# A change to a kernel

A Trainium2 kernel in raw Bass. Each change is traced through the code before it is run; then its result is given, and at the end why.

## The inputs

From the reference program:

~~~python
D_MODEL = 1024
BATCH = 1
SEQ = 2048
DEPTH = 1
DEC_BATCH = 8
DEC_SEQ = 8
PAST_LEN = 16384
PAGE_SIZE = 128
D_MIX = D_MODEL
HEAD_DIM = 64
W_CONV = D_MIX // 4
W_GMLP = D_MIX // 2
W_POOL = D_MIX - W_CONV - W_GMLP
N_GMLP_HEADS = W_GMLP // HEAD_DIM
POOL_WINDOWS = (2, 4, 8, 16)
N_POOL_GROUPS = len(POOL_WINDOWS)
POOL_GROUP_DIM = W_POOL // N_POOL_GROUPS
CONV_WIDTH = 3
CONV_BUF = CONV_WIDTH - 1
POOL_BUF = max(POOL_WINDOWS) - 1
CHUNK = 128
D_FF = 4 * D_MODEL
D_IN_PROJ = 3 * W_CONV + 2 * W_GMLP + W_POOL
DEEPNORM_ALPHA = (2.0 * DEPTH) ** 0.25
DEEPNORM_BETA = (8.0 * DEPTH) ** -0.25
LN_EPS = 1e-5
kernel_name = "hymba_conv_gmlp_pool_deepnorm_adaln_step"
_drawn_inputs = setup_inputs
def setup_inputs(seed: int = 0) -> dict:
    key = jax.random.key(seed)
    ks = jax.random.split(key, 24)
    def nrm(k, shape, scale=1.0):
        return jax.random.normal(k, shape, jnp.float32) * scale
    return {
        "x_prompt": nrm(ks[0], (BATCH, SEQ, D_MODEL)),
        "x_sample": nrm(ks[1], (DEC_BATCH, DEC_SEQ, D_MODEL)),
        "c_prompt": nrm(ks[2], (BATCH, D_MODEL)),
        "c_sample": nrm(ks[3], (DEC_BATCH, D_MODEL)),
        "state_conv": nrm(ks[4], (DEPTH, DEC_BATCH, CONV_BUF, W_CONV)),
        "state_pool": nrm(ks[5], (DEPTH, DEC_BATCH, POOL_BUF, W_POOL)),
        "w_ada": nrm(ks[6], (DEPTH, D_MODEL, 6 * D_MODEL), 0.5 * D_MODEL ** -0.5),
        "b_ada": nrm(ks[7], (DEPTH, 6 * D_MODEL), 0.01),
        "w_in": nrm(ks[8], (DEPTH, D_MODEL, D_IN_PROJ), D_MODEL ** -0.5),
        "conv_w": nrm(ks[9], (DEPTH, CONV_WIDTH, W_CONV), CONV_WIDTH ** -0.5),
        "sgu_g": 1.0 + nrm(ks[10], (DEPTH, W_GMLP), 0.1),
        "sgu_b": nrm(ks[11], (DEPTH, W_GMLP), 0.01),
        "w_s": nrm(ks[12], (DEPTH, N_GMLP_HEADS, CHUNK, CHUNK), CHUNK ** -0.5),
        "b_s": 1.0 + nrm(ks[13], (DEPTH, N_GMLP_HEADS, CHUNK), 0.1),
        "pool_w": nrm(ks[14], (DEPTH, N_POOL_GROUPS, POOL_GROUP_DIM, POOL_GROUP_DIM), POOL_GROUP_DIM ** -0.5),
        "pool_scale": 1.0 + nrm(ks[15], (DEPTH, W_POOL), 0.1),
        "w_out": nrm(ks[16], (DEPTH, D_MIX, D_MODEL), DEEPNORM_BETA * D_MIX ** -0.5),
        "ln1_g": 1.0 + nrm(ks[17], (DEPTH, D_MODEL), 0.1),
        "ln1_b": nrm(ks[18], (DEPTH, D_MODEL), 0.01),
        "w_up": nrm(ks[19], (DEPTH, D_MODEL, D_FF), D_MODEL ** -0.5),
        "w_down": nrm(ks[20], (DEPTH, D_FF, D_MODEL), DEEPNORM_BETA * D_FF ** -0.5),
        "ln2_g": 1.0 + nrm(ks[21], (DEPTH, D_MODEL), 0.1),
        "ln2_b": nrm(ks[22], (DEPTH, D_MODEL), 0.01),
    }
def setup_inputs(seed=0):
    import zlib
    import numpy as np
    out = dict(_drawn_inputs(seed))
    spreads = {}
    factors = {'b_ada': 3.207,
     'sgu_b': 5.525,
     'b_s': 4.395,
     'pool_scale': 8.0,
     'ln1_b': 5.796,
     'ln2_b': 5.699}
    for name, (base, spread) in spreads.items():
        noise = np.random.default_rng([zlib.crc32(name.encode()), seed]).standard_normal(out[name].shape)
        drawn = base * np.exp(spread * noise) if base else spread * noise
        out[name] = __import__('jax').numpy.asarray(drawn.astype(out[name].dtype))
    for name, factor in factors.items():
        out[name] = (out[name] * factor).astype(out[name].dtype)
    return out
~~~

## The kernel

This version passes the check below. Parts that the changes do not touch are left out, as marked.

~~~python
from contextlib import ExitStack
import concourse.bass as bass
from concourse import mybir
F32 = mybir.dt.float32
F32R = mybir.dt.float32r
I32 = mybir.dt.int32
ACT = mybir.ActivationFunctionType
ALU = mybir.AluOpType
P = 128
D = 1024
KD = D // P
SEQ = 2048
GT = 512
SUPERS = SEQ // GT
NB, DT = 8, 8
ST = NB * DT
W_CONV, W_GMLP, W_POOL = 256, 512, 256
FF = 4 * D
HEADS = 8
HALF = D // 2
COL_B, COL_C, COL_X = 0, W_CONV, 2 * W_CONV
COL_U = 3 * W_CONV
COL_V = COL_U + W_GMLP
COL_P = COL_V + W_GMLP
CONV_BUF, POOL_BUF = 2, 15
# ... lines 26 to 29 left out
SH1, SC1, G1, SH2, SC2, G2 = range(6)
# ... lines 31 to 33 left out
SLAB_FM, SLAB_O = 4, 16
# ... lines 35 to 94 left out
N_FM = 12
# ... lines 96 to 101 left out
V_BANK = [4, 5, 6, 7, 3]
N_ADA = 24
ADA_COLS = 6 * D // N_ADA
ADA_FIRST = 2 * D // ADA_COLS
# ... lines 106 to 118 left out
TAB_ROWS = [6 * KD, KD, KD, W_GMLP // P, W_POOL // P, 3 * W_CONV // P]
TAB = [sum(TAB_ROWS[0:i]) for i in range(len(TAB_ROWS) + 1)]
# ... lines 121 to 144 left out
def set_banks(e, t):
    if e < SUPERS:
        return [2 * (t % 2), 2 * (t % 2) + 1]
    return [2, 3] if e == SUPERS else [1, 3]
# ... lines 149 to 157 left out
def mixer_stages(s, vector):
    nt, first = tiles_of(s), s == 0
# ... lines 160 to 169 left out
    if first:
        out, u = [], ADA_FIRST
        for x in a:
            out.append(x)
            if x[0] == "F":
                for _ in range(2 if x[1] < 4 else 1):
                    out.append(("A", u))
                    u += 1
                if x[1] == 0:
# ... lines 179 to 186 stand in the diff
    ctx = ExitStack()
    with ctx:
        ctx.enter_context(nc.allow_non_contiguous_dma(reason="small tables turned by the DMA, once"))
        def sb(name, shape, dt=F32):
            return ctx.enter_context(nc.sbuf_tensor(name, shape, dt))
        def sem(name):
            return ctx.enter_context(nc.semaphore(name))
# ... lines 194 to 197 left out
        def at(phase, name, shape, dt=F32):
# ... lines 199 to 212 left out
        g1row = at("mixer", "g1row", [P, D])
        xs = at("mixer", "xs", [P, 2, D])
        siluT = at("mixer", "siluT", [P, KD, 32])
# ... lines 216 to 218 left out
        rows = at("mlp", "rows", [P, 3, D])
# ... lines 220 to 222 left out
        hA = sb("hA", [P, 2, KD, GT + ST], F32R)
        mix0 = (nc.sbuf_base + 31) // 32 * 32
        sb("mix_place", [P, 2 * KD * (GT + ST)])
        mix = nc.alloc_sbuf_tensor_at("mix", [P, 2, KD, GT + ST], F32R, offset=mix0)
        hid_a = nc.alloc_sbuf_tensor_at("hid_a", [P, 2, 2, PRODUCTS, Q], F32R, offset=mix0)
# ... lines 228 to 236 stand in the diff
        modT = sb("modT", [P, 6 * KD, 1 + NB])
        scale2 = sb("scale2", [P, KD, 1 + NB])
        bias2 = sb("bias2", [P, KD, 1 + NB])
        gs = sb("gs", [P, D])
        htmp = sb("htmp", [P, 2, GT + ST])
# ... lines 242 to 245 left out
        zstate = sb("zstate", [P, 2, NB * CONV_BUF])
        pstate = sb("pstate", [P, 2, NB * POOL_BUF])
        st = sb("st", [P, 5, 2, 6])
        sel = sb("sel", [P, 1 + NB])
        tabs = sb("tabs", [P, TAB[-1]])
# ... lines 251 to 255 left out
        ps = ctx.enter_context(nc.psum_tensor("ps", [P, 8, 512], F32))
# ... lines 257 to 265 left out
        pp_ = scratch(POOL_BUF + GT)
        psm = scratch(NB * (POOL_BUF + DT)).rearrange("p (b n) -> p b n", b=NB)
        bufA = scratch(GT + ST)
# ... lines 269 to 275 stand in the diff
        def last_sum(j):
            return more_sums[:, j // 2 % 2, HALF * (j % 2):HALF * (j % 2) + HALF]
        sample_sums = pair_sums[:, :, :].rearrange("p k n -> p (k n)")
        sums_of = [lambda i: acc[:, 4, HALF * i:HALF * i + HALF],
# ... lines 280 to 282 left out
                   lambda i: acc[:, i, HALF:], lambda i: acc[:, i, 0:HALF]]
        STATES = [(o_conv_p[0, 0], CONV_BUF, 0), (o_conv_s[0].rearrange("b r c -> (b r) c"), NB * CONV_BUF, 1),
                  (o_pool_p[0, 0], POOL_BUF, 2), (o_pool_s[0].rearrange("b r c -> (b r) c"), NB * POOL_BUF, 3)]
# ... lines 286 to 295 stand in the diff
        ada_tr = sem("ada_tr")
        ada_T = sem("ada_T")
        ada_rows_in = [sem(f"ada_rows_in{i}") for i in range(2)]
# ... lines 299 to 317 stand in the diff
        s_chain = sem("s_chain")
# ... lines 319 to 322 left out
        stage_in = [sem(f"stage_in{i}") for i in range(2)]
# ... lines 324 to 328 left out
        xt_tr = sem("xt_tr")
        x_tmp = sem("x_tmp")
        x_split = sem("x_split")
# ... lines 332 to 338 left out
        fm_evac = sem("fm_evac")
# ... lines 340 to 347 left out
        n_stored = sem("n_stored")
# ... lines 349 to 419 left out
        def n_rows(s, t):
            return x_norm[s * GT + P * t:s * GT + P * t + rows_of(t), :]
        block = ctx.enter_context(nc.Block())
        @block.sync
        def _(sp):
            def ada_weights(u):
                if u >= 6:
                    sp.wait_ge(ada_mm, 4 * (u - 5 if u < ADA_FIRST else u - 1))
                sp.dma_start(ada_buffer(u), w_ada[u].rearrange("p (k n) -> p k n", k=KD)
                             ).then_inc(ada_in[u % 8], 16)
            def ada_rows_load(u):
                if is_gate(u):
                    if gate_turn(u) == 0:
                        sp.wait_ge(s_ident, 1)
# ... lines 434 to 437 left out
            def ada_rows_out(u):
                if is_gate(u):
                    sp.wait_ge(ada_T, u + 1)
                    sp.dma_start(mod_rows[:, ada_col(u):ada_col(u) + ADA_COLS], ada_rows(u)
                                 ).then_inc(ada_out[u // 2 % 2], 16)
            def ada_piece(u):
# ... lines 444 to 472 stand in the diff
                                 prep[0:DT, 1, :].rearrange("p (h i) -> p h i", h=HEADS)[:, :, 0:DT]
                                 ).then_inc(s_corner, 16)
            def slab(g, free=True):
# ... lines 476 to 478 left out
                if g < MLP0:
                    n = g % MIX_SLABS
                    dst, src = raw[:, slot, :], w_in[n] if n < SLAB_O else w_out[n - SLAB_O]
                else:
# ... lines 483 to 485 left out
                    if kind == "U":
                        src = w_up[4 * k + i]
                    elif kind == "P":
                        src = w_down_v[:, 4 * k + i, :]
                    elif B >= T1:
                        src = w_mix[B - T1, k]
                    else:
                        dst = dst.rearrange("p (q n) -> p q n", q=2)
                        col = HALF if B == B22 else 0
                        src = w_pair_v[:, k, :, 0 if B == B11 else 1, col:col + HALF]
                sp.dma_start(dst, src).then_inc(raw_loaded[slot], 16)
# ... lines 497 to 501 left out
            def weight_mix(g):
# ... lines 503 to 510 left out
                for c, (after, buf) in enumerate(MIX_JOBS):
                    turn = [x for _, x in MIX_JOBS[0:c]].count(buf)
                    b, q, cols = mix_view(c)
                    if g == after:
# ... lines 515 to 521 stand in the diff
                            sp.dma_start(mix_buf[buf][:, HALF * i:HALF * i + HALF].rearrange("p (d n) -> p d n", d=2),
                                         w_pair_v[:, b, q, i, :].rearrange("p (d n) -> p d n", d=2)[:, :, cols]
# ... lines 524 to 532 stand in the diff
            def load_residual(s):
                for t in range(4):
                    sp.dma_start(xt[:, t, :], x_prompt[0, s * GT + P * t:s * GT + P * t + P, :]
                                 ).then_inc(x_loaded[t], 16)
            def load_gs(which):
                for b in range(NB):
                    sp.dma_start(gs[DT * b:DT * b + DT, :],
                                 bcast(mod_rows[1 + b, which * D:which * D + D], DT)).then_inc(gs_loaded, 16)
            def store_n(s):
                for t in range(tiles_of(s)):
# ... lines 543 to 546 left out
                    sp.dma_start(n_rows(s, t), xt[0:rows_of(t), t, :]).then_inc(n_stored, 16)
            def store_y(s, t):
# ... lines 549 to 555 left out
                    dst = y_prompt[0, s * GT + P * t:s * GT + P * t + P, :]
# ... lines 557 to 576 stand in the diff
                             ).then_inc(gate_in, 16)
# ... lines 578 to 582 left out
            sp.wait_ge(x_split, 8)
            sp.dma_start(g1row[:, 0:W_GMLP], bcast(sgu_b[0], P)).then_inc(bias_in, 16)
# ... lines 585 to 598 left out
            sp.wait_ge(ada_mm, 4 * N_ADA)
# ... lines 600 to 602 left out
            for i in range(2):
                sp.wait_ge(ada_out[i], 16 * (N_ADA - ADA_FIRST) // 4)
            sp.dma_start(g1row[:, :], bcast(mod_rows[0, G1 * D:G1 * D + D], P)).then_inc(g1_loaded, 16)
# ... lines 606 to 608 left out
            for s in range(1, SUPERS):
                for n in range(MIX_SLABS):
# ... lines 611 to 613 left out
                    if n == 13:
# ... lines 615 to 621 stand in the diff
                            sp.dma_start(xs[0:ST, 1, W_GMLP * i:W_GMLP * i + W_GMLP], bcast(row[0], ST)
# ... lines 623 to 634 left out
            def next_n(s, t):
# ... lines 636 to 643 left out
                sp.dma_start(next_rows[t], n_rows(s + 1, t)).then_inc(n_stage, 16)
            def load_n(s, t):
# ... lines 646 to 649 left out
                sp.dma_start(xt[0:rows_of(t), t, :], n_rows(s, t)).then_inc(n_in[t], 16)
            def load_ln(g, b):
                sp.dma_start(rows[:, LN_G, :], bcast(g[0], P)).then_inc(rows_loaded, 16)
                sp.dma_start(rows[:, LN_B, :], bcast(b[0], P)).then_inc(rows_loaded, 16)
            for n, (kind, b, i) in enumerate(MLP_ORDER):
# ... lines 655 to 658 left out
                if s == 0:
                    if (r, i) == (1, 2):
                        store_n(SUPERS - 1)
                    if (r, i) == (2, 1):
                        sp.wait_ge(n_stored, 64 * SUPERS + 16)
# ... lines 664 to 666 left out
                    if (r, i) == (2, 3):
                        sp.wait_ge(st_rows, 8)
                        for dst, k, q in STATES:
                            sp.dma_start(dst, gs[0:k, 2 * P * q:2 * P * q + 2 * P]).then_inc(st_stored, 16)
# ... lines 671 to 700 left out
        def _(pool):
# ... lines 702 to 707 left out
            step(pool.memset(gs[:, 2 * ADA_COLS:], 0.0))
            step(pool.memset(ident[:, :], 0.0))
            pool.affine_select(out=ident[:, :], in_=ident[:, :], compare_op=ALU.not_equal, fill=1.0,
# ... lines 711 to 717 stand in the diff
                q, c = 64 * (g % 2), g // 2
# ... lines 719 to 732 left out
            v = prep[0:ST, 0, 2 * P:2 * P + HEADS * ST].rearrange("p (h i) -> p h i", h=HEADS)
            step(pool.affine_select(out=wsS[0:ST, :, :], in_=v, compare_op=ALU.is_ge, fill=0.0,
                                    base=0, pattern=[[0, HEADS], [1, ST]], channel_multiplier=-1))
# ... lines 736 to 741 stand in the diff
            def gate_acc(s, t):
# ... lines 743 to 791 left out
            for n, t in enumerate((3, 2, 1)):
                pool.wait_ge(x_scaled, n + 2)
                for h in range(2):
# ... lines 795 to 799 left out
                    pool.tensor_tensor(xt[:, t, cols], xt[:, t, cols], last_sum(j), ALU.add).then_inc(last_added, 1)
            for n, t in enumerate((3, 4)):
# ... lines 802 to 809 stand in the diff
                    return
# ... lines 811 to 817 left out
            def ada_turned(u):
                act.wait_ge(ada_tr, u + 1)
                bank = 1 + 2 * (u % 2)
                if is_gate(u):
                    act.activation(ada_rows(u), ps[0:1 + NB, bank, 0:ADA_COLS], ACT.Copy).then_inc(ada_T, 1)
# ... lines 823 to 826 left out
                for q in range(2):
                    ins = act.activation(modT[:, k + q, :], ps[:, bank, (1 + NB) * q:(1 + NB) * (q + 1)],
# ... lines 829 to 860 stand in the diff
                act.wait_ge(v_stats, count)
                act.activation(v_place(t, tiles_of(s)), ps[0:rows_of(t), V_BANK[t], :], ACT.Identity,
                               bias=ln_now[2][0:rows_of(t), t:t + 1],
                               scale=ln_now[1][0:rows_of(t), t:t + 1]).then_inc(v_norm, 1)
            def o_normal(s, t):
                act.wait_ge(o_stats, s + 1)
                act.activation(xt[:, t, :], xt[:, t, :], ACT.Identity, bias=ln_end[2][:, t:t + 1],
                               scale=ln_end[1][:, t:t + 1]).then_inc(xn_act, 1)
# ... lines 869 to 896 left out
            def high_sample(f):
                act.activation(sample_hid(f, 0), htmp[:, f % 2, GT:], ACT.Copy).then_inc(sample_hi, 1)
# ... lines 899 to 916 left out
            def n_features(e, k):
# ... lines 918 to 923 left out
                act.activation(hA[:, 0, k, 0:GT], x, ACT.Copy).then_inc(n_high, 1)
            def end_normal(t, count):
                act.wait_ge(e_stats, count)
                r = rows_of(t)
                act.activation(xt[0:r, t, :], xt[0:r, t, :], ACT.Identity, bias=ln_end[2][0:r, t:t + 1],
                               scale=ln_end[1][0:r, t:t + 1]).then_inc(e_norm, 1)
# ... lines 930 to 941 left out
            for s in range(SUPERS):
                nt, g0 = tiles_of(s), MIX_SLABS * s
                for n in range(MIX_SLABS):
# ... lines 945 to 960 left out
                    if n == 4 and s == 0:
                        for t in range(4):
# ... lines 963 to 969 stand in the diff
                s = b // BLOCKS
# ... lines 971 to 1000 left out
            for t in (0, 3, 2, 1):
                act.activation(xt[:, t, :], xt[:, t, :], ACT.Copy, scale=ALPHA).then_inc(x_scaled, 1)
# ... lines 1003 to 1014 left out
        def _(pe):
# ... lines 1016 to 1019 left out
            def ada_product(u):
# ... lines 1021 to 1028 stand in the diff
                    ins = pe.matmul(ps[q:q + 32, 1 + 2 * (u % 2), 0:ADA_COLS], siluT[:, k, :], buf[:, k, :],
                                    start=(k < 4), stop=(k >= 4))
                    if k >= 4:
                        ins.then_inc(ada_mm, 1)
            def ada_turn(u):
# ... lines 1034 to 1041 left out
                else:
                    for q in range(2):
# ... lines 1044 to 1079 stand in the diff
                        ins = mm3(ps[0:r, V_BANK[t], :], hA[:, 0, k, tokens(t)], hA[:, 1, k, tokens(t)],
                                  W[:, n, 0, 512 * kk:512 * kk + 512], W[:, n, 1, 512 * kk:512 * kk + 512],
                                  k == 0, k == KD - 1)
# ... lines 1083 to 1098 stand in the diff
            for n in range(3):
                ada_product(2 * n + 2)
# ... lines 1101 to 1115 stand in the diff
                w = W[:, g % SLOTS, :, :].rearrange("p l (k n) -> p l k n", k=KD)
                for c, (a, b) in enumerate(chunks(nt)):
# ... lines 1118 to 1128 left out
                            first = ins
                return first, ins
# ... lines 1131 to 1144 stand in the diff
                ins.then_inc(xt_tr, 1)
            def mixer(s):
# ... lines 1147 to 1150 left out
                for stage in mixer_stages(s, False):
                    if stage[0] == "F":
                        f = stage[1]
                        turns = fm_turns(nt, first)
                        if f >= turns:
                            pe.wait_ge(fm_evac, s * N_FM + f - turns + 1)
# ... lines 1157 to 1163 left out
                    elif stage[0] == "B":
                        pe.wait_ge(s_prep, 2)
                        pe.wait_ge(bias_in, 16)
                        pe.wait_ge(fm_evac, 1)
# ... lines 1168 to 1190 left out
                def o_product(h, q, t):
                    r = rows_of(t)
                    for kk, k in enumerate(O_PAIRS[q]):
                        ins = mm3(ps[0:r, o_bank(h, t, nt), :], mix[:, 0, k, tokens(t)], mix[:, 1, k, tokens(t)],
# ... lines 1195 to 1202 stand in the diff
                        pe.wait_ge(lo_done, g0 + n + 1)
                        if h == 0:
# ... lines 1205 to 1207 left out
                        for t in range(nt):
                            if h == 0 and q == 0 and t >= 3:
                                pe.wait_ge(mix_ready, 8 * s + 3 + t)
                            if h == 1 and q == 0:
                                if nt == 4:
                                    pe.wait_ge(x_split, 8 * (s + 1) + (6 if t < 2 else 8))
# ... lines 1214 to 1217 left out
                                if t == nt - 1:
                                    ins.then_inc(slab_used, 1)
# ... lines 1220 to 1230 stand in the diff
                mixer(s)
            def up(b, i):
# ... lines 1233 to 1235 left out
                if f == 0:
                    pe.wait_ge(x_split, KD * (SUPERS + 1))
                w = W[:, g % SLOTS, :, :].rearrange("p l (k n) -> p l k n", k=KD)
                for c, (lo, hi) in enumerate(chunks(nt)):
# ... lines 1240 to 1250 left out
                    for k in range(KD):
                        if begins and s and c == 0:
                            pe.wait_ge(x_split, KD * (SUPERS + s) + k + 1)
# ... lines 1254 to 1355 left out
        def _(dve):
# ... lines 1357 to 1362 left out
            def do(ins):
                step(ins)
                sync()
            def signal(ins, sem_, value):
                ins.then_inc(sem_, 1)
                dve.wait_ge(sem_, value)
            def tables_turned():
                dve.wait_ge(s_ident, 1)
# ... lines 1371 to 1378 stand in the diff
                                         None, ALU.add), s_biasT, 1)
            def second_modulation():
                dve.wait_ge(ada_T, N_ADA)
# ... lines 1382 to 1422 left out
            def split(hi, lo, x):
                do(dve.tensor_copy(hi, x))
                return dve.tensor_tensor(lo, x, hi, ALU.subtract)
            def modulate_sample(o, src, mul, add):
# ... lines 1427 to 1437 stand in the diff
                x = acc[:, 0, 0:KD * ST].rearrange("p (k n) -> p k n", k=KD)
                signal(split(hA[:, 0, :, GT:GT + ST], hA[:, 1, :, GT:GT + ST], x), xs_split, 1)
# ... lines 1440 to 1453 left out
            def x0_feature(k):
                dve.wait_ge(x_tmp, k + 1)
                signal(split(hA[:, 0, k, 0:GT], hA[:, 1, k, 0:GT], htmp[:, k % 2, 0:GT]), x_split, k + 1)
            def x_tile(e, t):
                for half in range(2):
                    n = 8 * e + 2 * t + half + 1
                    dve.wait_ge(x_tmp, n)
# ... lines 1461 to 1466 stand in the diff
                o = gs[0:ST, 0:W_GMLP]
                do(dve.tensor_tensor(o, v_rows1[0:ST, :], xs[0:ST, 1, 0:W_GMLP], ALU.mult))
                signal(dve.tensor_tensor(o, o, xs[0:ST, 1, W_GMLP:], ALU.add), v_rows, 1)
            def sgu_tile(s, t, count):
                dve.wait_ge(sgu_done, 8 * s + 2 * count)
                r = rows_of(t)
                for pair in range(4):
                    src, dst = ps[:, V_BANK[t], r * pair:r * pair + r], sg[:, pair, tokens(t)]
                    table = gate_tab[:, pair, 0:r]
                    if t == 4:
                        src = src.rearrange("p (b i) -> p b i", b=NB)
# ... lines 1478 to 1488 left out
            def copy_pieces(s, f, nt, bank, prompt, sample, other=None):
                ps_ = pieces(bank, nt)
                for n, (src, a) in enumerate(ps_):
# ... lines 1492 to 1495 left out
                    else:
                        src = src.rearrange("p (b i) -> p b i", b=NB)
# ... lines 1498 to 1500 left out
                    if n == len(ps_) - 1:
                        ins.then_inc(fm_evac, 1)
# ... lines 1503 to 1542 left out
            def pool_fm(s, nt, f, bank):
# ... lines 1544 to 1557 left out
                for z, cut, n, d, shape in seqs:
                    L = POOL_BUF + n
                    A, B = shape(bufA), shape(bufB)
# ... lines 1561 to 1613 left out
            def mixer(s):
# ... lines 1615 to 1631 left out
                for stage in mixer_stages(s, True):
# ... lines 1633 to 1644 left out
                    elif stage[0] == "E":
                        second_modulation()
# ... lines 1647 to 1654 stand in the diff
                dve.wait_ge(g1_loaded, 16)
# ... lines 1656 to 1662 left out
                for t in range(2, nt):
# ... lines 1664 to 1674 stand in the diff
            x0_sample()
            dve.wait_ge(s_prep, 2)
# ... lines 1677 to 1885 left out
            for n, t in enumerate((2, 1, 0)):
                x = xt[:, t, :].rearrange("p (h n) -> p h n", h=2)
# ... lines 1888 to 1895 stand in the diff
def slabs(w, parts):
    tiles = w[0].reshape(-1, P, w.shape[2])
    out = [tiles[ks, :, cols].transpose(1, 0, 2).reshape(P, -1) for ks, cols in parts]
    return out
def kernel(**inputs):
# ... lines 1901 to 1904 left out
    parts = {"w_in": [(slice(2 * n, 2 * n + 2), slice(COL_V, COL_V + W_GMLP)) for n in range(SLAB_FM)]
             + [(every, slice(c, c + P)) for c in FM_COLS],
# ... lines 1907 to 1913 stand in the diff
        a = np.ascontiguousarray(inputs[name])
        arrays[f"in_{name}"] = a
        args.append(nc.dram_tensor(f"in_{name}", a.shape, mybir.dt.from_np(a.dtype), kind="ExternalInput").ap())
    for i, shape in enumerate(_OUTS):
# ... lines 1918 to 1924 left out
~~~

## The check

Each version is built for the chip and then run in the instruction-level simulator with its race detector on. The run must end, and the outputs must be finite and agree with the reference within bounds. A version can fail by a data race, a semaphore race, a deadlock, NaN or inf, wrong values, a read of memory that it has not written, or a refusal by the build. The simulator fills memory that was never written with NaN and refuses most reads of bytes that still belong to an earlier tile.

## Change 1, to the kernel above

~~~diff
--- before.py
+++ after.py
@@ -179,8 +179,8 @@
                     out.append(("B", 0))
         a = out + [("E", u - 1)]
     return [x for x in a if not (vector and x[0] == "A")]
-def decoder_layer_kernel(nc, x_prompt, x_sample, c_prompt, c_sample, state_conv, state_pool,
-                         w_ada, b_ada, w_in, conv_w, sgu_g, sgu_b, w_s, b_s, pool_w, pool_scale,
+def decoder_layer_kernel(nc, x_prompt, x_sample, x_turned, xs_turned, c_turned, conv_turned, pool_turned,
+                         tables, w_ada, b_ada, w_in, sgu_g, sgu_b, w_s, b_s, pool_w,
                          w_out, ln1_g, ln1_b, w_up, w_down, ln2_g, ln2_b,
                          y_prompt, y_sample, o_conv_p, o_pool_p, o_conv_s, o_pool_s, o_v_s,
                          mod_rows, x_norm, w_mix):
@@ -228,9 +228,8 @@
         hid_s = nc.alloc_sbuf_tensor_at("hid_s", [P, 2, 6, 2 * ST], F32R, offset=mix0 + 16 * PRODUCTS * Q)
         sum_s = nc.alloc_sbuf_tensor_at("sum_s", [P, ST], F32, offset=mix0 + 16 * PRODUCTS * Q + 96 * ST)
         ada_early = nc.alloc_sbuf_tensor_at("ada_early", [P, 2, KD, ADA_COLS], F32, offset=mix0)
-        w_s_rows = nc.alloc_sbuf_tensor_at("w_s_rows", [P, D], F32, offset=mix0 + 16 * D)
         prep = nc.alloc_sbuf_tensor_at("prep", [P, 2, D], F32, offset=mix0 + 20 * D)
-        c_rows = nc.alloc_sbuf_tensor_at("c_rows", [P, D], F32, offset=mix0 + 28 * D)
+        c_feat = nc.alloc_sbuf_tensor_at("c_feat", [P, KD * (1 + NB)], F32, offset=mix0 + 28 * D)
         xt = sb("xt", [P, 5, D])
         acc = sb("acc", [P, 5, D])
         ident = sb("ident", [P, P])
@@ -269,7 +268,7 @@
         bufB = scratch(GT + ST)
         zlast = scratch(2 * (CONV_BUF + NB * CONV_BUF)).rearrange("p (c n) -> p c n", c=2)
         plast = scratch(2 * (POOL_BUF + NB * POOL_BUF)).rearrange("p (c n) -> p c n", c=2)
-        x0_tile = [acc[:, 4, :], xs[:, 1, :], g1row[:, :], xs[:, 0, :]]
+        x0_chunk = [acc[:, 4, :], xs[:, 1, :], g1row[:, :], xs[:, 0, :]]
         fold = pstate[:, 0, 0:ST]
         next_rows = [gs[:, :], xt[:, 4, :], rows[:, LN_G, :], rows[:, LN_B, :]]
         mix_buf = [xt[:, 4, :], gs[:, :]]
@@ -286,10 +285,9 @@
         s_c = sem("s_c")
         s_pre = sem("s_pre")
         s_tab = sem("s_tab")
-        s_tT = sem("s_tT")
         gate_in = sem("gate_in")
         xs_in = sem("xs_in")
-        x0_loaded = sem("x0_loaded")
+        x0_in = [sem(f"x0_in{j}") for j in range(4)]
         ada_in = [sem(f"ada_in{i}") for i in range(8)]
         ada_mm = sem("ada_mm")
         ada_row = sem("ada_row")
@@ -299,19 +297,15 @@
         ada_out = [sem(f"ada_out{i}") for i in range(2)]
         s_biasT = sem("s_biasT")
         s_sel = sem("s_sel")
-        x0_tr = sem("x0_tr")
         s_mod2 = sem("s_mod2")
         s_corner = sem("s_corner")
         s_fence = sem("s_fence")
-        s_cT = sem("s_cT")
         s_ident = sem("s_ident")
         xs_split = sem("xs_split")
-        xs_tr = sem("xs_tr")
         s_silu = sem("s_silu")
-        s_prepe = sem("s_prepe")
         s_prep = sem("s_prep")
         s_pool0 = sem("s_pool0")
-        s_pret = sem("s_pret")
+        s_ws = sem("s_ws")
         bias_in = sem("bias_in")
         bias_done = sem("bias_done")
         bias_kept = sem("bias_kept")
@@ -444,29 +438,14 @@
                 ada_weights(u)
                 ada_rows_out(u - 3)
                 ada_rows_load(u)
-            def x0_load(t):
-                sp.dma_start(x0_tile[t], x_prompt[0, P * t:P * t + P, :]).then_inc(x0_loaded, 16)
-            sp.dma_start(c_rows[0:1, :], c_prompt).then_inc(s_c, 16)
-            sp.dma_start(c_rows[1:1 + NB, :], c_sample).then_inc(s_c, 16)
-            tables = [b_ada[0].rearrange("(q p) -> q p", p=P), ln1_g[0].rearrange("(q p) -> q p", p=P),
-                      ln1_b[0].rearrange("(q p) -> q p", p=P), sgu_g[0].rearrange("(q p) -> q p", p=P),
-                      pool_scale[0].rearrange("(q p) -> q p", p=P),
-                      conv_w[0].rearrange("w (c p) -> (w c) p", p=P)]
-            for i, src in enumerate(tables):
-                sp.dma_start(gs[TAB[i]:TAB[i + 1], 0:P], src).then_inc(s_tab, 16)
-            ada_weights(0)
-            sp.dma_start(w_s_rows[:, :].rearrange("p (h j) -> p h j", h=HEADS),
-                         w_s[0].rearrange("h i j -> i h j")).then_inc(s_pre, 16)
-            sp.dma_start(htmp[0:NB * CONV_BUF, 0, 0:W_CONV],
-                         state_conv[0].rearrange("b r c -> (b r) c")).then_inc(s_pre, 16)
-            sp.dma_start(htmp[0:NB * POOL_BUF, 1, 0:W_POOL],
-                         state_pool[0].rearrange("b r c -> (b r) c")).then_inc(s_pre, 16)
+            def x0_load(j):
+                sp.dma_start(x0_chunk[j], x_turned[0, j]).then_inc(x0_in[j], 16)
             def corners():
                 sp.wait_ge(s_prep, 1)
                 for g in range(4):
                     q, c = 64 * (g % 2), g // 2
                     sp.dma_start(prep[q:q + 64, 0, P * c + q:P * c + q + 64], pool_w[0, g]).then_inc(s_corner, 16)
-                sp.wait_ge(s_pret, 1)
+                sp.wait_ge(s_ws, 16)
                 for b in range(NB):
                     sp.dma_start(prep[DT * b:DT * b + DT, 0, 2 * P:2 * P + HEADS * ST].rearrange(
                                      "p (h i) -> p h i", h=HEADS)[:, :, DT * b:DT * b + DT],
@@ -515,7 +494,7 @@
                         if turn:
                             sp.wait_ge(mix_stored[buf], 16 * turn)
                         elif buf == 0:
-                            sp.wait_ge(xs_tr, 1)
+                            sp.wait_ge(xs_split, 1)
                         else:
                             sp.wait_ge(ada_tr, N_ADA)
                         for i in range(2):
@@ -524,9 +503,9 @@
                                          ).then_inc(mix_in[buf], 16)
             def stage(e, t):
                 if t >= 2 or e > 1:
-                    sp.wait_ge(xt_tr, 4 * (e - 1) + t - 1)
+                    sp.wait_ge(x_tmp, 8 * e + 2 * t - 2)
                 if e < SUPERS:
-                    src = x_prompt[0, e * GT + P * t:e * GT + P * t + P, :]
+                    src = x_turned[e, t]
                 else:
                     src = n_rows(0, t)
                 sp.dma_start(xs[:, t % 2, :], src).then_inc(stage_in[t % 2], 16)
@@ -557,20 +536,29 @@
                 else:
                     dst = y_sample.rearrange("b t d -> (b t) d")
                 sp.dma_start(dst, xt[0:rows_of(t), t, :]).then_inc(y_stored[t], 16)
+            sp.dma_start(c_feat[:, :], c_turned).then_inc(s_c, 16)
+            ada_weights(0)
+            sp.dma_start(tabs[:, :], tables).then_inc(s_tab, 16)
+            x0_load(0)
+            ada_weights(1)
             slab(0, free=False)
-            for t in range(4):
-                x0_load(t)
-            for u in range(1, 4):
-                ada_weights(u)
+            sp.dma_start(prep[:, 1, :], w_s).then_inc(s_ws, 16)
+            sp.dma_start(zstate[:, :, :].rearrange("p c n -> p (c n)"), conv_turned).then_inc(s_pre, 16)
+            sp.dma_start(pstate[:, :, :].rearrange("p c n -> p (c n)"), pool_turned).then_inc(s_pre, 16)
+            x0_load(1)
+            ada_weights(2)
+            ada_weights(3)
             slab(1, free=False)
+            x0_load(2)
             ada_weights(4)
             ada_weights(5)
             corners()
             slab(2, free=False)
+            x0_load(3)
             ada_weights(6)
             ada_weights(7)
             slab(3)
-            sp.dma_start(xt[0:ST, 4, :], x_sample.rearrange("b t d -> (b t) d")).then_inc(xs_in, 16)
+            sp.dma_start(xt[:, 4, 0:KD * ST], xs_turned).then_inc(xs_in, 16)
             for half in range(2):
                 sp.dma_start(gate_tab[64 * half:64 * half + 64, :, :],
                              bcast(b_s[0].rearrange("(q two) i -> two q i", two=2)[half], 64)
@@ -615,7 +603,7 @@
                         sp.wait_ge(n_stored, 64 * s)
                         load_residual(s)
                     if n == 7 and s == SUPERS - 1:
-                        sp.wait_ge(xt_tr, 4 * s)
+                        sp.wait_ge(x_tmp, 8 * s + 8)
                         for i in range(2):
                             sp.wait_ge(mix_stored[i], 16 * [x for _, x in MIX_JOBS].count(i))
                         for i, row in enumerate((sgu_g, sgu_b)):
@@ -711,7 +699,7 @@
                                base=0, pattern=[[-1, P]], channel_multiplier=1).then_inc(s_ident, 1)
             for m in (ln_now, ln_end):
                 step(pool.memset(m[0][:, :, :], 1.0))
-            pool.memset(prep[:, :, :], 0.0).then_inc(s_prep, 1)
+            pool.memset(prep[:, 0, :], 0.0).then_inc(s_prep, 1)
             step(pool.memset(zcarry[:, :, :], 0.0))
             step(pool.memset(pcarry[:, :, :], 0.0))
             for g, w in enumerate(WINDOWS):
@@ -736,6 +724,7 @@
             v = prep[:, 0, 0:2 * P].rearrange("p (c n) -> p c n", c=2)
             step(pool.tensor_copy(pwT[:, 0, :, :], v))
             step(pool.tensor_tensor(pwT[:, 1, :, :], v, pwT[:, 0, :, :], ALU.subtract))
+            pool.wait_ge(s_ws, 16)
             v = prep[:, 1, :].rearrange("p (h i) -> p h i", h=HEADS)
             pool.affine_select(out=wsT[:, :, :], in_=v, compare_op=ALU.is_ge, fill=0.0,
                                base=0, pattern=[[0, HEADS], [1, P]], channel_multiplier=-1).then_inc(s_prep, 1)
@@ -802,8 +791,9 @@
                 end_rows(t, n + 1)
         @block.scalar
         def _(act):
-            act.wait_ge(s_cT, 1)
-            act.activation(siluT[:, :, 0:1 + NB], ps[:, 0, 0:KD * (1 + NB)].rearrange("p (k n) -> p k n", k=KD),
+            act.wait_ge(s_c, 16)
+            act.wait_ge(s_ident, 1)
+            act.activation(siluT[:, :, 0:1 + NB], c_feat[:, :].rearrange("p (k n) -> p k n", k=KD),
                            ACT.Silu).then_inc(s_silu, 1)
             def hi_part(g, free=True):
                 if g >= N_SLABS:
@@ -829,32 +819,39 @@
                                          ACT.Identity, bias=biasT[:, k + q:k + q + 1])
                 ins.then_inc(ada_T, 1)
             def x0_affine(k):
-                act.wait_ge(x0_tr, k + 1)
+                act.wait_ge(x0_in[k // 2], 16)
                 act.wait_ge(ada_T, 2 * (k // 2) + 2)
                 if k >= 2:
                     act.wait_ge(x_split, k - 1)
-                act.activation(htmp[:, k % 2, 0:GT], ps[:, 2 * (k % 2), :], ACT.Identity,
+                act.activation(htmp[:, k % 2, 0:GT], x0_chunk[k // 2][:, GT * (k % 2):GT * (k % 2) + GT], ACT.Identity,
                                bias=modT[:, SH1 * KD + k, 0:1], scale=modT[:, SC1 * KD + k, 0:1]
                                ).then_inc(x_tmp, 1)
+            def x_chunk(e, j):
+                act.wait_ge(stage_in[j % 2], 16 * (2 * (e - 1) + j // 2 + 1))
+                if j < 2:
+                    act.wait_ge(fm_evac, N_FM * (e - 1) + (12 if j or e == 1 else 10))
+                else:
+                    act.wait_ge(x_split, 8 * e + 2 * j - 2)
+                for a in range(2):
+                    k = 2 * j + a
+                    act.activation(ps[:, set_banks(e, j)[a], :], xs[:, j % 2, GT * a:GT * a + GT], ACT.Identity,
+                                   bias=modT[:, SH1 * KD + k, 0:1], scale=modT[:, SC1 * KD + k, 0:1]
+                                   ).then_inc(x_tmp, 1)
+                if e > 1 and j < 2:
+                    act.wait_ge(x_tmp, 8 * e + 2 * j + 2)
+                    act.dma_start(xs[:, j, :], x_turned[e, j + 2]).then_inc(stage_in[j], 16)
             def x_affine(e, t):
-                act.wait_ge(xt_tr, 4 * (e - 1) + t + 1)
-                if e > 1 and t < 2:
-                    if e < SUPERS:
-                        src = x_prompt[0, e * GT + P * (t + 2):e * GT + P * (t + 2) + P, :]
-                    else:
-                        act.wait_ge(n_stored, 64)
-                        src = n_rows(0, t + 2)
-                    act.dma_start(xs[:, t, :], src).then_inc(stage_in[t], 16)
-                if e == SUPERS and t == 0:
+                act.wait_ge(xt_tr, t + 1)
+                if t < 2:
+                    act.wait_ge(n_stored, 64)
+                    act.dma_start(xs[:, t, :], n_rows(0, t + 2)).then_inc(stage_in[t], 16)
+                if t == 0:
                     act.wait_ge(s_mod2, 1)
                 for half in range(2):
                     for q in range(4):
                         k = 4 * half + q
                         tile = ps[:, set_banks(e, t)[half], P * q:P * q + P]
-                        if e < SUPERS:
-                            shift, scale = modT[:, SH1 * KD + k, 0:1], modT[:, SC1 * KD + k, 0:1]
-                        else:
-                            shift, scale = bias2[:, k, 0:1], scale2[:, k, 0:1]
+                        shift, scale = bias2[:, k, 0:1], scale2[:, k, 0:1]
                         ins = act.activation(tile, tile, ACT.Identity, bias=shift, scale=scale)
                     ins.then_inc(x_tmp, 1)
             def v_normal(s, t, count):
@@ -963,7 +960,7 @@
                             v_normal(s, t, s + nt - 3)
                     hi_part(g0 + n + SLOTS)
                     if n in (15, 16, 17, 18) and nt == 4:
-                        x_affine(s + 1, n - 15)
+                        x_chunk(s + 1, n - 15)
                     if n in (16, 17, 18, 19) and nt == 5:
                         x_affine(s + 1, n - 16)
             def begin_sums(b, j):
@@ -1021,8 +1018,6 @@
                 pe.wait_ge(ada_in[u % 8], 16 * (u // 8 + 1))
                 if u >= 2:
                     pe.wait_ge(ada_T, u - 1)
-                if u in (ADA_FIRST, ADA_FIRST + 1):
-                    pe.wait_ge(xs_split, 1)
                 buf = ada_buffer(u)
                 for k in range(KD):
                     q = 32 * (k % 4)
@@ -1044,36 +1039,16 @@
                         ins = pe.matmul(ps[:, 1 + 2 * (u % 2), (1 + NB) * q:(1 + NB) * (q + 1)],
                                         ada_part(u)[:, P * q:P * q + P], sel[:, :], start=True, stop=True)
                 ins.then_inc(ada_tr, 1)
-            pe.wait_ge(s_c, 32)
-            pe.wait_ge(s_ident, 1)
-            for k in range(KD):
-                ins = pe.transpose(ps[:, 0, (1 + NB) * k:(1 + NB) * (k + 1)],
-                                   c_rows[0:1 + NB, P * k:P * k + P], ident[0:1 + NB, 0:1 + NB])
-            ins.then_inc(s_cT, 1)
-            pe.wait_ge(s_tab, 16 * len(TAB_ROWS))
-            pe.transpose(ps[:, 4, 0:TAB[-1]], gs[0:TAB[-1], 0:P], ident[0:TAB[-1], 0:TAB[-1]]).then_inc(s_tT, 1)
             pe.wait_ge(s_silu, 1)
             ada_product(0)
-            pe.wait_ge(s_pre, 48)
-            for c in range(2):
-                pe.transpose(ps[:, 5, 16 * c:16 * c + 16], htmp[0:16, 0, P * c:P * c + P], ident[0:16, 0:16])
-            for c in range(2):
-                pe.transpose(ps[:, 5, 128 + 120 * c:128 + 120 * c + 120],
-                             htmp[0:120, 1, P * c:P * c + P], ident[0:120, 0:120])
-            for h in range(HEADS):
-                ins = pe.transpose(ps[:, 6 + h // 4, P * (h % 4):P * (h % 4) + P],
-                                   w_s_rows[:, P * h:P * h + P], ident[:, :])
-            ins.then_inc(s_prepe, 1)
             def v_slab(s, n):
                 nt = tiles_of(s)
                 pe.wait_ge(lo_done, MIX_SLABS * s + n + 1)
-                if s == 0:
-                    pe.wait_ge(x_split, 2 * n + 2)
+                pe.wait_ge(x_split, 8 * s + 2 * n + 2)
                 order = v_order(nt) if n else range(nt)
                 for pos, t in enumerate(order):
                     r = rows_of(t)
                     if n == 0 and s:
-                        pe.wait_ge(x_split, 8 * s + 2 * min(t, 3) + 2)
                         pe.wait_ge(o_evac, 8 * (s - 1) + (t + 1 if t < 4 else 8))
                     for kk in range(2):
                         k = 2 * n + kk
@@ -1083,16 +1058,6 @@
                     if n == 3 and pos < nt - 1:
                         ins.then_inc(v_done, 1)
                 ins.then_inc(slab_used, 1)
-            def x0_transposes(k):
-                if k >= 2:
-                    pe.wait_ge(x_tmp, k - 1)
-                for t in range(4):
-                    ins = pe.transpose(ps[:, 2 * (k % 2), P * t:P * t + P],
-                                       x0_tile[t][:, P * k:P * k + P], ident[:, :])
-                ins.then_inc(x0_tr, 1)
-            pe.wait_ge(x0_loaded, 64)
-            x0_transposes(0)
-            x0_transposes(1)
             ada_product(1)
             ada_turn(0)
             ada_turn(1)
@@ -1101,15 +1066,7 @@
                 ada_product(2 * n + 3)
                 ada_turn(2 * n + 2)
                 ada_turn(2 * n + 3)
-                x0_transposes(2 * n + 2)
-                x0_transposes(2 * n + 3)
                 v_slab(0, n)
-            pe.wait_ge(xs_in, 16)
-            pe.wait_ge(ada_T, ADA_FIRST)
-            for k in range(KD):
-                ins = pe.transpose(ps[:, 1 + 2 * (k // 4), P * (k % 4):P * (k % 4) + ST],
-                                   xt[0:ST, 4, P * k:P * k + P], ident[0:ST, 0:ST])
-            ins.then_inc(xs_tr, 1)
             v_slab(0, 3)
             def fm_product(g, x, bank, nt):
                 pe.wait_ge(lo_done, g + 1)
@@ -1131,14 +1088,10 @@
             def x_transposes(e, t):
                 src = xs[:, t % 2, :]
                 pe.wait_ge(stage_in[t % 2], 16 * (2 * (e - 1) + t // 2 + 1))
-                if e < SUPERS and t < 2:
-                    pe.wait_ge(fm_evac, N_FM * (e - 1) + (12 if t or e == 1 else 10))
-                    if e == 1 and t == 0:
-                        pe.wait_ge(ada_T, N_ADA)
-                elif e == SUPERS and t == 0:
+                if t == 0:
                     pe.wait_ge(fm_evac, N_FM * SUPERS)
-                elif t:
-                    pe.wait_ge(x_split, 8 * e + 2 * (t - 2 if e < SUPERS else t - 1) + 2)
+                else:
+                    pe.wait_ge(x_split, 8 * e + 2 * t)
                 for k in range(KD):
                     ins = pe.transpose(ps[:, set_banks(e, t)[k // 4], P * (k % 4):P * (k % 4) + P],
                                        src[:, P * k:P * k + P], ident[:, :])
@@ -1195,8 +1148,6 @@
                                   W[:, q, 0, 512 * kk:512 * kk + 512], W[:, q, 1, 512 * kk:512 * kk + 512],
                                   q == 0 and kk == 0, q == 3 and kk == 1)
                     return ins
-                if nt == 4:
-                    x_transposes(s + 1, 0)
                 for h in range(2):
                     for q in range(4):
                         n = SLAB_O + 4 * h + q
@@ -1220,11 +1171,7 @@
                             ins = o_product(h, q, t)
                             if q == 3 and t < nt - 1:
                                 ins.then_inc(o_done, 1)
-                            if (h, q, t, nt) == (0, 1, 0, 4):
-                                x_transposes(s + 1, 1)
                         ins.then_inc(slab_used, 1)
-                        if h == 0 and nt == 4 and 1 <= q < 3:
-                            x_transposes(s + 1, q + 1)
                         if h == 0 and nt == 5:
                             x_transposes(s + 1, q)
             for s in range(SUPERS):
@@ -1371,8 +1318,7 @@
                 do(dve.tensor_tensor(sel[:, :], ident[:, 0:1 + NB], ident[:, 32:33 + NB], ALU.add))
                 do(dve.tensor_tensor(sel[:, :], sel[:, :], ident[:, 64:65 + NB], ALU.add))
                 dve.tensor_tensor(sel[:, :], sel[:, :], ident[:, 96:97 + NB], ALU.add).then_inc(s_sel, 1)
-                dve.wait_ge(s_tT, 1)
-                do(dve.tensor_copy(tabs[:, :], ps[:, 4, 0:TAB[-1]]))
+                dve.wait_ge(s_tab, 16)
                 do(dve.tensor_scalar(biasT[:, SC1 * KD:SC1 * KD + KD], biasT[:, SC1 * KD:SC1 * KD + KD], 1.0, None,
                                      ALU.add))
                 signal(dve.tensor_scalar(biasT[:, SC2 * KD:SC2 * KD + KD], biasT[:, SC2 * KD:SC2 * KD + KD], 1.0,
@@ -1427,11 +1373,11 @@
                 do(dve.tensor_tensor(o, src, mul, ALU.mult))
                 do(dve.tensor_tensor(o, o, add, ALU.add))
             def x0_sample():
-                dve.wait_ge(xs_tr, 1)
+                dve.wait_ge(xs_in, 16)
                 x = acc[:, 0, 0:KD * ST].rearrange("p (k b t) -> p k b t", k=KD, b=NB)
                 for half in range(2):
                     ks = slice(4 * half, 4 * half + 4)
-                    src = ps[:, 1 + 2 * half, :].rearrange("p (k n) -> p k n", k=4)[:, :, 0:ST]
+                    src = xt[:, 4, 4 * ST * half:4 * ST * half + 4 * ST].rearrange("p (k n) -> p k n", k=4)
                     mul, add = (modT[:, q * KD + 4 * half:q * KD + 4 * half + 4, 1:].unsqueeze(3)
                                 .to_broadcast([P, 4, NB, DT]) for q in (SC1, SH1))
                     modulate_sample(x[:, ks], src.rearrange("p k (b t) -> p k b t", b=NB), mul, add)
@@ -1461,6 +1407,12 @@
                     ks = slice(4 * half, 4 * half + 4)
                     x = ps[:, set_banks(e, t)[half], :].rearrange("p (k n) -> p k n", k=4)
                     signal(split(hA[:, 0, ks, tokens(t)], hA[:, 1, ks, tokens(t)], x), x_split, n)
+            def x_pair(e, j):
+                for a in range(2):
+                    k = 2 * j + a
+                    dve.wait_ge(x_tmp, 8 * e + k + 1)
+                    signal(split(hA[:, 0, k, 0:GT], hA[:, 1, k, 0:GT], ps[:, set_banks(e, j)[a], :]),
+                           x_split, 8 * e + k + 1)
             def v_sample(s):
                 dve.wait_ge(v_norm, 4 * s + 1)
                 dve.wait_ge(sgu_rows, 32)
@@ -1647,8 +1599,8 @@
                     else:
                         pool_out(s, nt, stage[1])
                 if nt == 4:
-                    for t in range(4):
-                        x_tile(s + 1, t)
+                    for j in range(4):
+                        x_pair(s + 1, j)
                 else:
                     for t in range(3):
                         x_tile(s + 1, t)
@@ -1664,11 +1616,7 @@
                     x = xt[0:rows_of(t), t, :]
                     signal(normalise(x, x, t, ln_end), xn_dve, 2 * s + t - 1)
             tables_turned()
-            dve.wait_ge(s_prepe, 1)
-            do(dve.tensor_copy(zstate[:, :, :], ps[:, 5, 0:32].rearrange("p (c n) -> p c n", c=2)))
-            do(dve.tensor_copy(pstate[:, :, :], ps[:, 5, 128:368].rearrange("p (c n) -> p c n", c=2)))
-            dve.wait_ge(s_prep, 1)
-            dve.tensor_copy(prep[:, 1, :].rearrange("p (b n) -> p b n", b=2), ps[:, 6:8, :]).then_inc(s_pret, 1)
+            dve.wait_ge(s_pre, 32)
             for k in range(KD):
                 x0_feature(k)
             dve.wait_ge(ada_T, ADA_FIRST)
@@ -1888,8 +1836,8 @@
                 do(dve.scalar_tensor_tensor(x, x, ln_end[0][:, t, 0:1], ps[:, 2:4, :], ALU.subtract, ALU.mult))
                 signal(dve.scalar_tensor_tensor(x, x, ln_end[1][:, t:t + 1], ps[:, 0:2, :], ALU.mult, ALU.add),
                        y_ready, 4 * (SUPERS - 1) + n + 1)
-_INS = ["x_prompt", "x_sample", "c_prompt", "c_sample", "state_conv", "state_pool", "w_ada", "b_ada",
-        "w_in", "conv_w", "sgu_g", "sgu_b", "w_s", "b_s", "pool_w", "pool_scale", "w_out", "ln1_g",
+_INS = ["x_prompt", "x_sample", "x_turned", "xs_turned", "c_turned", "conv_turned", "pool_turned", "tables",
+        "w_ada", "b_ada", "w_in", "sgu_g", "sgu_b", "w_s", "b_s", "pool_w", "w_out", "ln1_g",
         "ln1_b", "w_up", "w_down", "ln2_g", "ln2_b"]
 _OUTS = [(1, SEQ, D), (NB, DT, D), (1, 1, CONV_BUF, W_CONV), (1, 1, POOL_BUF, W_POOL),
          (1, NB, CONV_BUF, W_CONV), (1, NB, POOL_BUF, W_POOL), (1, NB, DT, W_GMLP)]
@@ -1907,7 +1855,19 @@
              "w_out": [(slice(k, k + 2), slice(HALF * h, HALF * h + HALF)) for h in range(2) for k, _ in O_PAIRS],
              "w_up": [(every, slice(P * f, P * f + P)) for f in range(4 * BLOCKS)],
              "w_ada": [(every, slice(ada_col(u), ada_col(u) + ADA_COLS)) for u in range(N_ADA)]}
-    inputs = {**inputs, **{name: np.stack(slabs(inputs[name], p)) for name, p in parts.items()}}
+    laid = {name: np.stack(slabs(inputs[name], p)) for name, p in parts.items()}
+    def turned(rows):
+        return rows.reshape(rows.shape[0], -1, P).transpose(2, 1, 0).reshape(P, -1)
+    x = inputs["x_prompt"][0].reshape(SUPERS, GT, 4, 2 * P)
+    laid["x_turned"] = np.stack([np.stack([turned(x[e, :, j]) for j in range(4)]) for e in range(SUPERS)])
+    laid["xs_turned"] = turned(inputs["x_sample"].reshape(ST, D))
+    laid["c_turned"] = turned(np.concatenate([inputs["c_prompt"], inputs["c_sample"]]))
+    laid["conv_turned"] = turned(inputs["state_conv"][0].reshape(NB * CONV_BUF, W_CONV))
+    laid["pool_turned"] = turned(inputs["state_pool"][0].reshape(NB * POOL_BUF, W_POOL))
+    laid["w_s"] = inputs["w_s"][0].transpose(2, 0, 1).reshape(P, HEADS * P)
+    small = [inputs[n][0] for n in ("b_ada", "ln1_g", "ln1_b", "sgu_g", "pool_scale", "conv_w")]
+    laid["tables"] = np.concatenate([a.reshape(-1, P) for a in small]).T
+    inputs = {**inputs, **laid}
     nc = bacc.Bacc("TRN2", target_bir_lowering=False, num_devices=1)
     arrays, args = {}, []
     for name in _INS:
~~~

### Trace

1. The diff, hunk by hunk.
 - Signature, `_INS`, host code: `x_turned`, `xs_turned`, `c_turned`, `conv_turned`, `pool_turned` and `tables` are added, `w_s` is re-laid, and several raw inputs are dropped.
 - Buffers: `w_s_rows` and `c_rows` go; `c_feat` [P,72] sits at `mix0 + 28*D`; `x0_tile` becomes `x0_chunk`.
 - Semaphores: `s_tT`, `x0_loaded`, `x0_tr`, `s_cT`, `xs_tr`, `s_prepe`, `s_pret` go; `x0_in[4]` and `s_ws` come.
 - Sync: new prologue loads; waits on `xt_tr` become waits on `x_tmp`.
 - Pool: only `prep[:, 0, :]` is cleared; a wait on `s_ws` is added.
 - Scalar: silu reads `c_feat`; `x0_affine` reads SBUF; `x_chunk` writes PSUM; `x_affine` serves e = 4 only.
 - PE: setup and x0 transposes go; `v_slab` waits per feature pair.
 - Vector: `x_pair` comes, `tabs` arrives by DMA, `x0_sample` reads `xt[:, 4]`.

2. Host layouts. `turned(rows)` gives [p, k*R + r] = rows[r, 128k+p]. For c, R = 9 gives 72 columns, matching "p (k n)" with n = 9. For xs, 8*64 = 512 = `KD * ST`, and a half starts at 4*64. For conv, 16 rows by 2 gives 32; for pool, 120 by 2 gives 240. `x_turned[e, j]` is turned from [512, 256], giving [P, 1024] with feature 2j+a at 512a, as `x0_affine` and `x_chunk` slice it. `x[e, :, j]` on shape (4,512,4,256) is right.

3. `w_s` and tables. `transpose(2, 0, 1)` of [h,i,j] gives [j, h, i], which is what a transpose of `w_s_rows[:, P*h...]` [i, j] gave. `np.concatenate(...)` rows: b_ada 48, ln1_g 8, ln1_b 8, sgu_g 4, pool_scale 2, conv_w 6. conv_w reshapes [3,256] to (w c) rows, matching "(w c) p". Total 76 = `TAB[-1]`. `.T` is a non-contiguous view, but `np.ascontiguousarray(inputs[name])` copies it.

4. `turned` ends with a reshape that copies, and `np.stack` copies. `w_s` passes as [P,1024] for `prep[:, 1, :]`. Dtypes stay fp32. Is `w_s[0]` or `x_prompt` still used elsewhere? `load_residual` uses `x_prompt`, which remains in the signature. Order of `_INS` against parameters: x_prompt, x_sample, x_turned, xs_turned, c_turned, conv_turned, pool_turned, tables, w_ada, b_ada, w_in, sgu_g, sgu_b, w_s, b_s, pool_w, w_out... agree. The local list `tables` inside sync is removed, so nothing shadows the parameter.

5. Overlaps at `mix0`. `ada_early` is [P,2,8,256] fp32 = 16 KiB = 16*D bytes. `prep` covers 20*D to 28*D, and `c_feat` 28*D to 28*D+288. `mix` is 2*8*576*4 = 36864 bytes = 36*D. `ada_early`, `prep` and `c_feat` are disjoint from each other. Nothing writes `mix` before the F stages, after silu.

6. Gs. `step(pool.memset(gs[:, 2 * ADA_COLS:], 0.0))` previously left columns 0:512 to others. Table rows used `gs[.., 0:P]`; that use is gone. The early `ada_rows` place is in omitted lines, which needed no `s_tT` wait in printed lines.

7. `prep` corners. Plane 0 is cleared, then `s_prep` 1; the DMA writes pool blocks; `sp.wait_ge(s_ws, 16)` orders the source plane 1 read. The second corner DMA reads `prep[0:DT, 1]`, first 8 partitions j and i of 0:8, as before. Pool waits on `s_corner` for plane 0 and `s_ws` for plane 1. `s_prep` 2 follows.

8. Clearing against use of plane 1: the `w_s` DMA writes plane 1 only, and the memset now touches plane 0 only. No collision.

9. `zstate` and `pstate`. `fold = pstate[:, 0, 0:ST]` is an alias; its use is in the MLP, omitted. Vector waits `s_pre` 32 = two DMAs of 16. Does the pool engine or another touch `zstate` early? Pool memsets `zcarry` and `pcarry`. The DMAs write nothing else.

10. `tabs`. Vector's `tables_turned` waits `s_tab` 16 before `biasT` on SC1. Is `biasT` a view of `tabs`? It was read after the copy to `tabs` with no printed copy, so it is a view of `tabs`. Other readers of `tabs` include the act's `ada_turned` bias. Act's omitted lines 823 to 826 presumably hold `s_biasT`. `s_sel` precedes.

11. Silu. Act waits `s_c` 16, one DMA, and `s_ident`. `siluT` is [P,KD,32]; columns 9:32 are cleared by pool in omitted lines before `s_ident` (the product reads `siluT[:, k, :]`); the new `s_ident` wait keeps the old ordering. PE then waits only `s_silu`; `ident` readers on PE include the transposes at e = 4, and `sel` readers wait `s_sel`, in omitted lines. PE observing `s_silu` implies `s_ident`.

12. x0 loading. `x0_chunk = [acc 4, xs 1, g1row, xs 0]`. Does `ada_buffer` share them? `ada_early` is in the mix area; others are omitted, and the passing code loaded the same four buffers before `ada_weights(1..3)`. `ada_weights(6)` waits for `ada_mm` 4; `x0_load(3)` comes before it, into `xs[:, 0]`. The earlier order put x0 loads in before weights 4 and 5, so buffers stay distinct across 0 to 5. Buffers for 6 and 7 or above could reuse earlier ones; u = 6,7 wait for u - 5 products.

13. Reuse of those buffers after x0. `g1row[:, 0:W_GMLP]` is loaded after `sp.wait_ge(x_split, 8)`, and all `x0_affine` reads precede that. `stage(1, 0)` and `stage(1, 1)` write `xs` with no wait of their own; they come after in program order, in omitted lines. `acc[:, 0]` in `x0_sample` differs from `acc[:, 4]`.

14. PE queue for s = 0. `ada_product(0)`, `ada_product(1)`, turns 0 and 1. `x0_affine(0)` waits `ada_T` 2 and `x0_in[0]`. `x0_affine(2)` waits `ada_T` 4, from turns 2 and 3 in n = 0. `v_slab(0, 0)` waits `x_split` 2. `v_slab(0, 3)` waits `x_split` 8 and needs `ada_T` 8: products to 7 are done at n = 2. No cycle. Slab(3) waits for `lo_done`/slot release.

15. Does x0_load(3) gate behind `corners()`? corners waits `s_prep` 1 from Pool and `s_ws`; slab(2) has no wait. Closed.

16. `ada_product` lost `xs_split` for u = 8, 9. Banks 1 and 3 formerly held xs transposes; now `x0_sample` reads `xt[:, 4]`. Is `ada_buffer(8)` in memory which `x0_sample` uses, `acc[:, 0]` or `xt`? The removed wait guarded PSUM on the PE; a DMA into a buffer was ordered by `ada_mm`, not by `xs_split`.

17. `xt[:, 4]` reuse: mix job 0 waits `xs_split` 1 before writing `xt[:, 4, :]`. `xs_in` load of 512 columns happens before it. Good.

18. x0_sample reads the modT columns of units 0 to 7 after `ada_T` 8. The old wait on `xs_tr` carried the same. Fine.

19. `x_chunk` banks. `set_banks(e, j)`: j = 0 gives 0,1; j = 1 gives 2,3; j = 2 gives 0,1; j = 3 gives 2,3. The act writes fp32, 512 columns, one bank each. For j < 2 it waits `fm_evac` 12(e-1)+12 or +10, as the transposes did. For e = 1, j = 0 that is 12. The ada banks 1 and 3: the old code also waited `ada_T` N_ADA = 24. `ada_turned` runs on act itself; ACT's own reads of banks 1 and 3 precede in the strict queue. But modulating shift and scale for features: units 0 to 7, done.

20. Same-engine WAR on PSUM: act reads bank 3 in `ada_turned(23)`, then act writes it much later, behind `fm_evac` 12. Vector's stage E waits `ada_T` 24 before the last `fm_evac` stages, or B stage, so the order is transitive. PE writes into banks 1 and 3 before that are ordered through `ada_tr`.

21. Does PE's fm work for s+1 or o_product collide with banks 0 to 3 now? `o_bank(h, t, nt)` is omitted; in h = 1 the printed wait `x_split, 8*(s+1) + (6 if t < 2 else 8)` guards. Banks 0,1 are free once j = 2 is split: `x_split` 8(s+1)+6; banks 2,3 at +8. `x_pair` signals 8e+k+1: after k = 5, 8e+6. This matches. h = 0 banks must be 4 to 7, as the transposes already held 0 to 3 then.

22. hA overwrite. `x_pair(s + 1, j)` writes `hA[:, :, k, 0:GT]`, all prompt tokens of features 2j, 2j+1. Old `x_tile` wrote one tile's tokens. Readers of hA of set s are the V and fm products, which end before `fm_evac` 12(s+1). Vector itself did that evacuation, and it runs x_pair after all stages. Closed.

23. v_slab for s ≥ 1. n = 0 waits `x_split` 8s+2, and uses k = 0,1; n = 3 waits 8s+8. fm products follow n = 3. For s = 3, the sample columns GT: of hA come from `xs_split`; x_split for e = 3 gives 32 at most. In `x_tile(4, t)`, n starts at 33. Consistent.

24. `x_chunk` for j ≥ 2 waits `x_split` 8e+2j-2: j = 2 gives 8e+2, which is x_pair 0; j = 3 gives 8e+4. Good. For k in pair, `x_tmp` reaches 8e+2j+2 after j. In `stage`: t ≥ 2 or e > 1 waits `x_tmp` 8e+2t-2: t = 2, e = 1 gives 10, chunk 0 of e = 1. For e = 2, t = 0: 14, chunk 2 of e = 1, slot 0. t = 1: 16, chunk 3. For e = 4, t = 0: 30. Correct.

25. Act's own DMA: e > 1, j < 2 waits `x_tmp` 8e+2j+2, its own completions, then writes `xs[:, j]`. `stage_in` count: e = 2, j = 0: 16*3 = 48; e = 1 used 2 per slot; then j = 2: 64. Sound. `x_tmp` at n == 7: 8*3+8 = 32.

26. `x_affine(4, t)` waits `xt_tr` t+1; PE increments only for e = 4, starting at 0. Any other `xt_tr` waiter would lie in omitted lines; one still counting 4*(e-1) would hang, but the diff rewrites the printed ones. `x_transposes(4, t)`: t = 1 waits `x_split` 34, formerly 8e+2(t-1)+2 = 34. Its banks are [2,3] at every t.

27. Position in act: `x_chunk(s + 1, n - 15)` at n = 15 to 18. n = 15 waits `fm_evac` 12(s+1) at s = 0 and 12s+10 at s = 1 and 2, while `hi_part(g0 + 15 + SLOTS)` is issued first. n = 17 waits `x_split` 8e+2 from vector, which precedes no later act work. Vector runs `x_pair` after its stages, and these need mix split and v_norm, issued at earlier n. h = 0 of PE waits `mix_ready`, not x. No cycle.

28. Bank conflict between act writing bank 1 while vector reads bank 0: different banks. Act writing bank 0 for j = 2 follows the split of both banks 0 and 1.

29. Forecast. Every counter meets its new base. The riskiest new access is `x_chunk` writing PSUM banks 0 to 3, closed by the `fm_evac` wait for j < 2 and the `x_split` wait for j ≥ 2. What remains is in unprinted lines, chiefly ada buffers and early readers of `tabs`. The expectation is a pass.

Verdict before the run: it passes the check (chance of passing: 75 in 100).

### Result

The version failed with a data race.

~~~text
RaceCondition: Single-core race (core 0)
WRITE(ps) without proper synchronization with prior op READ(ps) which is Activation instruction #94, but this WRITE is only synchronized with Activation instructions through #93.
Prior Instruction I-3421 : ACT Activation wait:S[ada_tr]>=23 out=[dt.float32@gs_set+768:[[1024, 9], [1, 256]]] in=[dt.float32@ps_set+512:[[4096, 9], [1, 256]], 0, 1, 0] func=ActivationFunctionType.Copy  update:S[ada_T]++1
Current Instruction I-3431 : ACT Activation out=[dt.float32@ps_set+512:[[4096, 128], [1, 512]]] in=[dt.float32@xs_57_set+512:[[2048, 128], [1, 512]], dt.float32@modT_set+9:[[432, 128], [1, 1]], dt.float32@modT_set+81:[[432, 128], [1, 1]], 0] func=ActivationFunctionType.Identity  update:S[x_tmp]++1
~~~

## Trying a fix

The prior operation, `wait:S[ada_tr]>=23`, is `ada_turned(22)`: ACT reads bank 1 and raises `ada_T` to 23. The current write, to `ps_set+512`, is feature 1 in `x_chunk(1, 0)`. Step 19 relies on ACT's queue, which does not prove that the read has finished. Step 20's alternative fails too: `("E", u - 1)` stands after the F stages, so its `ada_T` wait need not precede `fm_evac` 12. `ada_product(23)` waits only for `ada_T` 22. The change deleted `pe.wait_ge(ada_T, N_ADA)` from `x_transposes`, which ordered the old write, and gave `x_chunk` no replacement. Bank 3 has the same gap: `ada_turned(23)` against `x_chunk(1, 1)`. One wait for all `N_ADA` counts, before the first chunk's writes, covers both banks.

~~~diff
--- before.py
+++ after.py
@@ -831,4 +831,6 @@
                 if j < 2:
                     act.wait_ge(fm_evac, N_FM * (e - 1) + (12 if j or e == 1 else 10))
+                    if e == 1 and j == 0:
+                        act.wait_ge(ada_T, N_ADA)
                 else:
                     act.wait_ge(x_split, 8 * e + 2 * j - 2)
~~~

`ada_T` reaches 24 only after the reads of units 22 and 23 complete, so the writes to banks 1 and 3 follow both. The wait should not deadlock: the old PE wait already required 24 before `x_affine(1, 0)`, which stood at the same place in ACT's program, so `ada_turned(23)` precedes it. No space or count changes. The remaining risk is another order that the removed PE transposes supplied to left-out lines. Chance of passing: 77 in 100.

The patched version passed the check.

The run confirms that one wait for `N_ADA` closes the reported pair and shows no further fault in the simulator; the patched version was not run on a chip. It cures the fault as the check sees it. It asks slightly more than needed: bank 1 needs only 23, bank 0 none. The bank 3 gap is read from the printed lines alone: left-out waits, such as those in `hi_part`, stand between `ada_turned(23)` and `x_chunk(1, 1)`, and the gap was not tested alone.

## Why change 1 failed

The rule, as the check applies it: one engine's queue order does not order a PSUM write after its own earlier read; a wait or an explicit drain must show that read complete. Before the change, PE's wait for `N_ADA` came before its transposes, and the scalar engine waited on `xt_tr`. The Trainium skill calls ScalarE strict FIFO and reports stale same-engine read-after-write; harm here on a chip is unsettled.

The trace in hindsight. Step 19 found the place: "the old code also waited `ada_T` N_ADA = 24". It then took issue order for completion.

Step 20's claim could have been tested against the printed interleaving, which places the last units late: two after each of F 0 to 3, one after each later F. Unit 22 then follows F 10 and unit 23 follows F 11. No printed chain delivers `ada_T` 23 before `fm_evac` 12.

Step 28 compared banks 0 and 1 only against vector reads. Step 29 called the `fm_evac` wait sufficient for `j < 2` and placed the remaining risk in unprinted lines, while the missing wait shows in printed ones.

To carry over. When a PSUM write moves to the engine that earlier read bytes which the write covers, list the waits deleted from the old writer and find, with its number, a semaphore wait, or an explicit drain, that proves that read complete. Queue position alone does not satisfy this check.
